# A change to a kernel

A Trainium2 kernel in raw Bass. Each change is traced through the code before it is run; then its result is given, and at the end why.

## The inputs

From the reference program:

~~~python
D_MODEL = 1024
BATCH = 1
SEQ = 256
DEPTH = 1
RET_WIDTH = D_MODEL
RET_HEADS = 8
RET_HEAD_DIM = RET_WIDTH // RET_HEADS
RET_CHUNK = 128
ROPE_BASE = 10000.0
LRU_WIDTH = D_MODEL
LRU_BLOCKS = 8
LRU_BLOCK_DIM = LRU_WIDTH // LRU_BLOCKS
LRU_C = 8.0
CONV_WIDTH = 4
MIX_WIDTH = RET_WIDTH + LRU_WIDTH
IN_SPLITS = (RET_WIDTH, 2 * RET_WIDTH, 3 * RET_WIDTH, 4 * RET_WIDTH, 4 * RET_WIDTH + LRU_WIDTH)
IN_WIDTH = 4 * RET_WIDTH + 2 * LRU_WIDTH
NORM_EPS = 1e-6
DEPTH_2 = 2
CTX_LEN = 256
GRID_W = 64
N_BRANCH = 3
BRANCH_W = D_MODEL // 2
HEAD_DIM = 64
ML_HEADS = 4
ML_HEAD_DIM = BRANCH_W // ML_HEADS
ML_CHUNK = 64
GQA_HEADS = BRANCH_W // HEAD_DIM
GQA_KV_HEADS = 2
GQA_GROUP = GQA_HEADS // GQA_KV_HEADS
NA_HEADS = BRANCH_W // HEAD_DIM
NA_WIN_R = 8
NA_WIN_C = 16
Q_BLOCK = 128
ROPE_THETA = 10000.0
FFN_DIM = ((8 * D_MODEL // 3 + 127) // 128) * 128
CONV_K = 3
EPS = 1e-6
IN_SPLITS_2 = tuple(sum(IN_SIZES[:i + 1]) for i in range(len(IN_SIZES) - 1))
def setup_inputs(seed=0):
    out = dict(first_inputs(seed))
    for name, value in second_inputs(seed + 1).items():
        if name != "x":
            out[name + "_2"] = value
    return out
def setup_inputs(seed=0):
    import zlib
    import numpy as np
    out = dict(_drawn_inputs(seed))
    spreads = {}
    factors = {'conv_b': 2.829,
     'gate_a_b': 34.225,
     'gate_x_b': 23.445,
     'g_post_ffn_2': 2.762,
     'g_ml_out_2': 3.097,
     'g_q_2': 8.0,
     'g_k_2': 8.0,
     'na_rpb_2': 25.557,
     'conv_b_2': 5.458}
    for name, (base, spread) in spreads.items():
        noise = np.random.default_rng([zlib.crc32(name.encode()), seed]).standard_normal(out[name].shape)
        drawn = base * np.exp(spread * noise) if base else spread * noise
        out[name] = jnp.asarray(drawn.astype(out[name].dtype))
    for name, factor in factors.items():
        out[name] = (out[name] * factor).astype(out[name].dtype)
    return out
~~~

## The kernel

This version passes the check below. Parts that the changes do not touch are left out, as marked.

~~~python
from contextlib import ExitStack
import numpy as np
import concourse.bass as bass
from concourse import mybir
F32 = mybir.dt.float32
F32R = mybir.dt.float32r
ACT = mybir.ActivationFunctionType
ALU = mybir.AluOpType
AX = mybir.AxisListType
P = 128
D = 1024
KD = D // P
T = 256
NT = T // P
TT = 2 * T
COLS = 512
KP = 2
RING = 4
RET_EVERY, RET_SKIP, GA_EVERY, ML_EVERY, GA_SKIP, GATE_EVERY = 4, 2, 1, 1, 6, 2
NA_EVERY, NA_SKIP = (2, 1.8), (18, 8)
MOD_BLOCKS = 6 * D // P
MOD_SLOTS, EARLY_MODS, EARLY_SLOTS = 2, 16, 4
BOTH_MODS = 2 * KD
EPS = 1e-6
HEADS = 8
MH = 4
AH = 8
HD = 64
BW = 512
FF = 2816
FB = FF // P
GRID = 64
WIN = 16
LAYERS = 2
NEG = -1e30
BIAS_SLOTS = 6
BIASES = 2 * AH
GATE_ROWS = 36
KV_COLS = 2 * P + 4 * MH
_VEC = [("norm_in_g", 8), ("conv_w", 32), ("conv_b", 8), ("gate_a_b", 8), ("gate_x_b", 8), ("lambda", 8)]
for _l in range(LAYERS):
    _VEC += [(f"b_mod{_l}", 48), (f"g_pre_mix{_l}", 8), (f"g_post_mix{_l}", 8), (f"g_pre_ffn{_l}", 8),
             (f"g_post_ffn{_l}", 8), (f"g_ml{_l}", 4), (f"ffn_w{_l}", 3 * 2 * FB), (f"ffn_b{_l}", 2 * FB),
             (f"i_bias{_l}", 1), (f"f_bias{_l}", 1)]
VAT, NV = {}, 0
for _n, _w in _VEC:
    VAT[_n] = NV
    NV += _w
_TAB = [("ident", 128), ("causal", 128), ("anticausal", 128), ("window", 64), ("rope_cos", 2 * HD),
        ("rope_sin", 2 * HD)]
TAT, NTAB = {}, 0
for _n, _w in _TAB:
    TAT[_n] = NTAB
    NTAB += _w
def ml_ranges(d, s, first):
    tiles = [t for t in range(first, 4) if ml_allowed(d, s, t)]
    out = []
    for t in tiles:
        if out and out[-1][1] == t * P:
            out[-1] = (out[-1][0], (t + 1) * P)
        else:
            out.append((t * P, (t + 1) * P))
    return out
def ml_allowed(d, s, t):
    if d == 0:
        return t >= s
    return s < 2 <= t or (s // 2 == t // 2 and s >= t)
def chunk(name, l, first, end, tiles=KD):
    return [(name, l, c, k) for c in range(first, end) for k in range(0, tiles, KP)]
def stream():
    out = chunk("w_in", 0, 0, 12)
    for first, end in ((KD, 2 * KD), (0, KD // 2), (KD // 2, KD)):
        for c in range(2):
            out += [("w_out", 0, c, k) for k in range(first, end, KP)]
    for l in range(LAYERS):
        out += chunk("w_in_2", l, 0, 9)
        out += chunk("w_in_2", l, 9, 11) + chunk("w_branch", l, 0, 2, BW // P)
        for b in (1, 2):
            for half in range(2):
                out += chunk("w_in_2", l, 9 + 2 * b + half, 10 + 2 * b + half)
                out += chunk("w_branch", l, 2 * b + half, 2 * b + half + 1, BW // P)
        out += chunk("w_out_2", l, 0, 2)
        out += chunk("w_up", l, 0, FB // 2)
        out += chunk("w_down", l, 0, 2, FB)
    return out
def piece(name, l, c):
    return stream().index((name, l, c, 0))
NPIECES = len(stream())
USED_COLS = [KV_COLS if name == "w_in_2" and c == 0 else COLS for name, _, c, _ in stream()]
FIRST_MERGE = stream().index(("w_in_2", 0, 9, 0))
WARM = 24
LAST_OUT = stream().index(("w_out", 0, 0, KD // 2))
FIRST_GA = stream().index(("w_in_2", 0, 3, 0))
# ... lines 94 to 100 stand in the diff
        at += [FIRST_MERGE + first + 4 + 2 * i // 3 for i in range(6)]
    for c in range(FB // 2):
        at += [FIRST_UP + 4 * c + 5 + i for i in range(2 if c < 4 else 4)]
    at += [FIRST_DOWN + 4 + i for i in range(4)]
    return at
def mod_place(m):
    if m < EARLY_MODS:
        return m % EARLY_SLOTS, m // EARLY_SLOTS + 1, m - EARLY_SLOTS if m >= EARLY_SLOTS else None
    n = m - EARLY_MODS
    slot = n % MOD_SLOTS
    return slot, EARLY_MODS // EARLY_SLOTS + n // MOD_SLOTS + 1, m - MOD_SLOTS if n >= MOD_SLOTS else m - EARLY_SLOTS
def build(nc, wst, mods_in, c_in, x_in, ctx_in, vec_in, tab_in, rot_in, decay_in, gatew_in, rowg_in, gout_in, bias_in, out, plan,
          planning):
    es = ExitStack()
    base = (nc.sbuf_base + 31) // 32 * 32
    KB = 1024
    def sb(name, shape, at, dt=F32):
        return nc.alloc_sbuf_tensor_at(name, shape, dt, offset=base + int(at))
    resid = [sb("resid_c", [P, NT, D], 0), sb("resid_x", [P, NT, D], 8 * KB)]
    hT_hi = sb("hT_hi", [P, 2, KD, T], 16 * KB, F32R)
    hT_lo = sb("hT_lo", [P, 2, KD, T], 32 * KB, F32R)
    w_raw = sb("w_raw", [P, RING, KP * COLS], 48 * KB)
    w_hi = sb("w_hi", [P, RING, KP, COLS], 64 * KB, F32R)
    w_lo = sb("w_lo", [P, RING, KP, COLS], 80 * KB, F32R)
    R = 96 * KB
    C = R + 88.0625 * KB
    decay = sb("decay", [P, HEADS, T], 0)
    xT_hi = sb("xT_hi", [P, KD, T], 16 * KB, F32R)
    xT_lo = sb("xT_lo", [P, KD, T], 24 * KB, F32R)
    gatew = sb("gatew", [P, 2, HEADS, P], 32 * KB)
    xc = sb("xc", [P, HEADS, T], 40 * KB)
    mix_hi = sb("mix_hi", [P, 2 * KD, T], R, F32R)
    mix_lo = sb("mix_lo", [P, 2 * KD, T], R + 16 * KB, F32R)
    lru_r = sb("lru_r", [P, HEADS, T], R)
    lru_i = sb("lru_i", [P, HEADS, T], R + 16 * KB)
    qT = sb("qT", [P, HEADS, T], R + 32 * KB)
    kT = sb("kT", [P, HEADS, T], R + 40 * KB)
    v1 = sb("v1", [P, NT, D], R + 48 * KB)
    sg = sb("sg", [P, NT, D], R + 56 * KB)
    glT = sb("glT", [P, HEADS, T], R + 73 * KB)
    rot = sb("rot", [P, 2, T], R + 81 * KB)
    rot_tmp = sb("rot_tmp", [P, 2, T], R + 83 * KB)
    sT = sb("sT", [P, 2, 3 * P], R + 85 * KB)
    xn1 = sb("xn1", [P, NT, D], R + 32 * KB)
    mod_w3 = sb("mod_w3", [P, D], R + 68 * KB)
    gout_row = sb("gout_row", [P, D], R + 64 * KB)
    S = R
    ntmp_low = sb("ntmp_low", [P, 4, TT], S)
    o_mix = sb("o_mix", [P, 2 * NT, D], S)
    merged = sb("merged", [P, KD, TT], S)
    aq = sb("aq", [P, 2 * NT, BW], S)
    ak = sb("ak", [P, 2 * NT, P], S + 8 * KB)
    kdup = sb("kdup", [P, 2 * NT, 2 * P], S + 10 * KB)
    ml_w = sb("ml_w", [P, 2, 2 * NT, TT], S)
    mqT = sb("mqT", [P, MH, TT], R + 16 * KB)
    mkT = sb("mkT", [P, MH, TT], R + 24 * KB)
    mv = sb("mv", [P, 2 * NT, MH, P + 1], R + 32 * KB)
    zo = sb("zo", [P, 2 * NT, BW], R + 40.0625 * KB)
    gprob = sb("gprob", [P, 4, TT], R + 48.0625 * KB)
    ptmp = sb("ptmp", [P, 4, TT], R + 48.0625 * KB)
    gqT_hi = sb("gqT_hi", [P, 4, TT], R + 56.0625 * KB, F32R)
    y_ga = sb("y_ga", [P, 4, TT], R + 56.0625 * KB)
    gkT_hi = sb("gkT_hi", [P, 2, TT], R + 64.0625 * KB, F32R)
    gqT_lo = sb("gqT_lo", [P, 4, TT], R + 72.0625 * KB, F32R)
    gkT_lo = sb("gkT_lo", [P, 2, TT], R + 80.0625 * KB, F32R)
    av = sb("av", [P, 2 * NT, P], R + 68.0625 * KB)
    nqT_hi = sb("nqT_hi", [P, 4, TT], R + 64.0625 * KB, F32R)
    y_na = sb("y_na", [P, 4, TT], R + 64.0625 * KB)
    nkT_hi = sb("nkT_hi", [P, 4, TT], R + 72.0625 * KB, F32R)
    nkT_lo = sb("nkT_lo", [P, 4, TT], 0, F32R)
    nv = sb("nv", [P, 2 * NT, BW], R + 80.0625 * KB)
    junk_nv = sb("junk_nv", [P, D], R + 84.0625 * KB)
    mg_hi = sb("mg_hi", [P, 4, TT], R + 72.0625 * KB, F32R)
    mg_lo = sb("mg_lo", [P, 4, TT], R + 80.0625 * KB, F32R)
    yT_hi = sb("yT_hi", [P, 4, TT], R + 16 * KB, F32R)
    yT_lo = sb("yT_lo", [P, 4, TT], R + 24 * KB, F32R)
    nbias = sb("nbias", [P, BIAS_SLOTS, 4, GRID], R + 32 * KB)
    nprob = sb("nprob", [P, 4, TT], R + 40.0625 * KB)
    fT_hi = sb("fT_hi", [P, FB, TT], R, F32R)
    fT_lo = sb("fT_lo", [P, FB, TT], R + 44 * KB, F32R)
    o_ffn = [sb("o_ffn_c", [P, NT, D], 24 * KB), sb("o_ffn_x", [P, NT, D], 40 * KB)]
    at = [C]
# ... lines 183 to 200 left out
    att = small("att", [P, 4, 4])
# ... lines 202 to 213 left out
    bnst = sb("bnst", [P, 4, 8], rows_at + 128)
# ... lines 215 to 382 left out
    ret_var = Counter("ret_var")
# ... lines 384 to 396 left out
    signals = (acol_ready, blank_ready, gates_clear, gates_ready, ak_raw, ak_ready, aq_ready, bias_used, conv_done, conv_mid, conv_ready, exp_done,
# ... lines 398 to 401 left out
               qk_root, qk_ss, resid_ready, ret_hi, ret_root, ret_var, ret_y, root_ready, rows_ready, xT_hi_ready,
# ... lines 403 to 411 left out
    def take(pe, key, pool="rot"):
# ... lines 413 to 433 left out
        last = l == LAYERS - 1
# ... lines 435 to 451 left out
        def tell(self, counter, key):
            inc = counter.next(key)
            self.at = counter.name, counter.n
            return inc
# ... lines 456 to 459 left out
        def last(self):
            return by_name[self.at[0]], self.at[1]
        def mark(self, counter, key):
            plan[(counter.name, key)] = self.at
    A, W = Steps("act_chain"), Steps("dve_chain")
    with nc.Block() as block:
# ... lines 466 to 519 left out
        def _(pe):
# ... lines 521 to 605 left out
            def ret_out(h):
                pe.wait_ge(*drained_at(("rs", h)))
                ps = take(pe, ("ro", h), "ret")
# ... lines 609 to 612 left out
                mm.then_inc(*filled(("ro", h)))
# ... lines 614 to 958 left out
        def _(act):
# ... lines 960 to 970 left out
            def ahead(key):
                split_hi(plan.get(("filled", key), (0, 0, 0, 0))[3] + RING - 1)
# ... lines 973 to 1036 left out
            def ret_sqrt(h):
                ahead(("ro", h))
                act.wait_ge(*ret_var.at(h))
                a.activation(bnst[:, h % 2, 6:8], bnst[:, 2 + h % 2, 0:2], ACT.Sqrt).then_inc(*A.tell(ret_root, h))
# ... lines 1041 to 1176 left out
            for l in range(LAYERS):
# ... lines 1178 to 1205 left out
                def attention(kind, y, prob):
                    def exponential(h, t):
# ... lines 1208 to 1216 left out
                        a.activation(prob[:, prob_of(h, t), 0:keys(t)], psum((kind, "s", l, h, t))[:, 0:keys(t)], ACT.Exp,
                                     bias=att[:, h % 4, 0:1], accum_out=ss[:, 32 + t % 2 * AH + h:33 + t % 2 * AH + h])\
# ... lines 1219 to 1436 left out
        def _(dve):
            v = nc.vector
            lo_done = [0]
            def split_lo(upto):
                while lo_done[0] < min(upto, NPIECES):
                    p = lo_done[0]
                    dve.wait_ge(hi_ready, p + 1)
                    used = slice(0, USED_COLS[p])
                    v.tensor_tensor(w_lo[:, p % RING, :, used], w_raw[:, p % RING, :].rearrange("p (k n) -> p k n", k=KP)[:, :, used],
                                    w_hi[:, p % RING, :, used].bitcast(F32), ALU.subtract).then_inc(lo_ready, 1)
                    lo_done[0] += 1
            def ahead(key, more=0):
                split_lo(plan.get(("filled", key), (0, 0, 0, 0))[3] + RING - 1 + more)
            v.memset(onrm[:, 0, 0:P], 0.0).then_inc(*W.tell(blank_ready, 0))
            v.memset(zero[:], 0.0).then_inc(*W.next())
            v.memset(eps[:], EPS).then_inc(*W.tell(eps_ready, 0))
# ... lines 1453 to 1470 left out
                                           xT_hi[:, k, :].bitcast(F32), ALU.mult, ALU.subtract)\
                        .then_inc(*(W.drain(("xT", g)) if j else W.next()))
                W.mark(xT_ready, g)
            split_lo(RING)
            dve.wait_ge(*lam_ready.at(0))
            v.tensor_scalar(lam[:, 3, :], V("lambda", 0, HEADS), -1.0, 0.0, ALU.mult, ALU.max).then_inc(*W.next())
            dve.wait_ge(*W.last())
            v.tensor_tensor(lam[:, 2, :], lam[:, 2, :], lam[:, 3, :], ALU.add).then_inc(*W.next())
            dve.wait_ge(*W.last())
            v.tensor_scalar(lam[:, 0, :], lam[:, 2, :], -8.0, None, ALU.mult).then_inc(*W.next())
            v.tensor_scalar(lam[:, 1, :], lam[:, 2, :], -16.0, None, ALU.mult).then_inc(*W.tell(lam_scaled, 0))
            after = mod_after()
            def modulations():
                for m in range(LAYERS * MOD_BLOCKS):
                    l, j = divmod(m, MOD_BLOCKS)
                    sets = 2 if l == 0 or j < BOTH_MODS else 1
                    split_lo(after[m] - 1)
                    slot, count, _ = mod_place(m)
                    dve.wait_ge(mod_loaded[slot], 16 * count)
                    if m:
                        dve.wait_ge(mod_used, m)
                    for s in range(sets):
                        w = mod_slot[slot]
                        product = w if s == sets - 1 else junk_of_mod(m)
                        mm = v.scalar_tensor_tensor(product, w, 1.0, c_rows[:, s, :], ALU.mult, ALU.mult,
                                                    accum_out=modT[:, l, j, s:s + 1])
                        mm.then_inc(*(W.next() if s < sets - 1 else (mod_used, 1)))
                        yield
            mods = modulations()
            def mod_ops(n):
                for _ in range(n):
                    next(mods, None)
            def mod_bias(l, j0, j1, sets, done):
                dve.wait_ge(mod_used, done)
                b = V(f"b_mod{l}", j0, j1 - j0).unsqueeze(2).to_broadcast([P, j1 - j0, sets])
                v.tensor_tensor(modT[:, l, j0:j1, 0:sets], modT[:, l, j0:j1, 0:sets], b, ALU.add).then_inc(*W.next())
            def rotate(key, dst, b, rotated, tk):
                ahead(key)
                dve.wait_ge(*swapped.at(key))
                dve.wait_ge(rot_loaded, 16)
                ps = psum(key)[:].rearrange("p (b t) -> p b t", b=2)
                v.tensor_tensor(rot_tmp[:], ps, rot[:, 0, :].unsqueeze(1).to_broadcast([P, 2, T]), ALU.mult).then_inc(*W.drain(key))
                v.tensor_tensor(dst[:, b:b + 2, :], dst[:, b:b + 2, :], rot[:, 1, :].unsqueeze(1).to_broadcast([P, 2, T]), ALU.mult)\
                    .then_inc(*W.next())
                dve.wait_ge(*W.last())
                v.tensor_tensor(dst[:, b:b + 2, :], dst[:, b:b + 2, :], rot_tmp[:], ALU.add).then_inc(*W.tell(rotated, tk))
                dve.wait_ge(*W.last())
            def conv_pair(i):
                key = (("in", i // 2), i % 2)
                ahead(key)
                dve.wait_ge(*taps_begun.at(i))
                for j in range(3):
                    if j:
                        dve.wait_ge(*W.last())
                    late = 3 - j
                    for n in (2 * i, 2 * i + 1):
                        ps = psum(key)[:, n % 2 * T:n % 2 * T + T - late]
                        v.scalar_tensor_tensor(xc[:, n, late:T], ps, V("conv_w", 8 * j + n), xc[:, n, late:T], ALU.mult, ALU.add)\
                            .then_inc(*(W.drain(key) if j == 2 and n % 2 else W.next()))
                for n in (2 * i, 2 * i + 1):
                    W.mark(conv_ready, n)
            def ret_decay(h):
                key = ("rs", h)
                ahead(key)
                dve.wait_ge(*filled_at(key))
                ps = psum(key)
                if h >= 2:
                    ahead(("ro", h - 2))
                    dve.wait_ge(*filled_at(("ro", h - 2)))
                v.tensor_tensor(sT[:, h % 2, 0:T], ps[:, 0:T], decay[:, h, :], ALU.mult).then_inc(*W.next())
                v.tensor_tensor(sT[:, h % 2, T:T + P], ps[:, T:T + P], decay[:, h, 0:P], ALU.mult).then_inc(*W.drain(key))
            def ret_stats(h):
                key = ("ro", h)
                ahead(key)
                dve.wait_ge(*filled_at(key))
                ps = psum(key)
                for t in range(NT):
                    v.bn_stats(bnst[:, t, 0:6], ps[:, t * P:(t + 1) * P]).then_inc(*W.next())
                    dve.wait_ge(*W.last())
                    v.bn_aggr(att[:, 2 * (h % 2) + t, 0:2], bnst[:, t, 0:6]).then_inc(*W.next())
# ... lines 1551 to 1561 stand in the diff
                if h >= 2:
                    ahead(("ry", h - 2))
                    dve.wait_ge(*filled_at(("ry", h - 2)))
                for t in range(NT):
                    v.tensor_scalar(onrm[:, h % 2, t * P:(t + 1) * P], ps[:, t * P:(t + 1) * P], mu[:, t:t + 1],
                                    bnst[:, 2 + h % 2, 2 + t:3 + t], ALU.subtract, ALU.mult)\
                        .then_inc(*(W.drain(key) if t == NT - 1 else W.next()))
            def ret_gate(h):
                dve.wait_ge(*W.last())
                o = onrm[:, h % 2, :].rearrange("p (t c) -> p t c", t=NT)
                v.tensor_tensor(o, o, sg[:, :, h * P:(h + 1) * P], ALU.mult).then_inc(*W.tell(ret_y, h))
            def ret_lo(h):
                ahead(("ry", h))
                dve.wait_ge(*ret_hi.at(h))
                v.tensor_tensor(mix_lo[:, h, :], psum(("ry", h))[:, 0:T], mix_hi[:, h, :].bitcast(F32), ALU.subtract)\
                    .then_inc(*W.drain(("ry", h)))
            def rotated(c, dst, ready, i):
                for g in range(2):
                    rotate((("in", c), g), dst, 2 * (i + g), ready, i + g)
            def lru_input(n):
                ahead(("gate", n))
                dve.wait_ge(*drained_at(("gate", n)))
                v.tensor_tensor(lru_i[:, n, :], lru_i[:, n, :], xc[:, n, :], ALU.mult).then_inc(*W.tell(lru_ix, n))
            def lru_gating(n):
                ahead((("in", 6 + n // 4), n % 4 // 2))
                dve.wait_ge(*drained_at((("in", 6 + n // 4), n % 4 // 2)))
                v.tensor_tensor(xc[:, n, :], xc[:, n, :], glT[:, n, :], ALU.mult).then_inc(*W.tell(lru_gated, n))
            def lru_lo(n):
                dve.wait_ge(*lru_hi.at(n))
                v.tensor_tensor(mix_lo[:, HEADS + n, :], xc[:, n, :], mix_hi[:, HEADS + n, :].bitcast(F32), ALU.subtract)\
                    .then_inc(*W.tell(lru_y, n))
            def lru_scan(n):
                dve.wait_ge(*lru_a.at(n))
                v.tensor_tensor_scan(xc[:, n, :], lru_r[:, n, :], lru_i[:, n, :], 0.0, ALU.mult, ALU.add).then_inc(*W.next())
            split_lo(RING + 1)
            dve.wait_ge(*c_ready.at(0))
            mod_ops(2)
            split_lo(6)
            for i in range(2):
                conv_pair(i)
                split_lo(8 + i)
            mod_ops(2)
            split_lo(10)
            for i in range(2, 4):
                conv_pair(i)
                split_lo(10 + i)
            mod_ops(2)
            rotated(2, qT, q_ready, 0)
            split_lo(15)
            mod_ops(2)
            split_lo(16)
            for n in range(4):
                lru_input(n)
            mod_ops(2)
            rotated(3, kT, k_ready, 0)
            split_lo(20)
            for n in range(4, HEADS):
                lru_input(n)
            mod_ops(2)
            split_lo(23)
            mod_ops(2)
# ... lines 1623 to 1647 stand in the diff
            lru_scan(4)
            ret_decay(3)
            lru_scan(5)
            ret_norm(2)
            ret_gate(2)
            ret_lo(1)
            for n in (6, 7):
                lru_scan(n)
            dve.wait_ge(*W.last())
            split_lo(32)
            for n in range(4):
                lru_gating(n)
            ret_norm(3)
            ret_gate(3)
            ret_lo(2)
            for n in range(4):
                lru_lo(n)
            split_lo(35)
            ret_lo(3)
            split_lo(36)
            for n in range(4, HEADS):
                lru_gating(n)
            for n in range(4, HEADS):
                lru_lo(n)
            mod_ops(2)
            split_lo(37)
            mod_ops(2)
            split_lo(38)
            rotated(8, qT, q_ready, 2)
            split_lo(40)
            mod_ops(2)
            split_lo(41)
            mod_ops(2)
            rotated(9, kT, k_ready, 2)
            split_lo(44)
            mod_ops(2)
            ret_decay(4)
            mod_ops(2)
            ret_decay(5)
            ret_norm(4)
            ret_decay(6)
            ret_norm(5)
            for g in range(2):
                ahead((("in", 11), g))
                dve.wait_ge(*drained_at((("in", 11), g)))
            ret_gate(4)
            ret_gate(5)
            ret_decay(7)
            ret_norm(6)
            ret_gate(6)
            ret_lo(4)
            ret_norm(7)
            ret_gate(7)
# ... lines 1701 to 1707 stand in the diff
                pre = V(f"g_pre_{which}{l}", 0, KD)
                dve.wait_ge(*W.last())
                n = 2 if l == 0 or which == "mix" else 1
                v.tensor_scalar(scol[:, :, 0:n], modT[:, l, 8 * (o + 1):8 * (o + 2), 0:n], 1.0, None, ALU.add).then_inc(*W.next())
                dve.wait_ge(*W.last())
                v.tensor_tensor(scol[:, :, 0:n], scol[:, :, 0:n], pre.unsqueeze(2).to_broadcast([P, KD, n]), ALU.mult)\
                    .then_inc(*W.next())
            def post_gains(l, which):
                o = 0 if which == "mix" else 3
                dve.wait_ge(*W.last())
                g_post = V(f"g_post_{which}{l}", 0, KD)
                n = 2 if l == 0 else 1
                v.tensor_tensor(gcol[:, :, 0:n], modT[:, l, 8 * (o + 2):8 * (o + 3), 0:n],
                                g_post.unsqueeze(2).to_broadcast([P, KD, n]), ALU.mult).then_inc(*W.tell(gcol_ready, (l, which)))
            def norm_diag(l, which, t):
                dve.wait_ge(*root_ready.at((l, which, t)))
                v.reciprocal(ss[:, 4 + t:5 + t], rs[:, 56 + t:57 + t]).then_inc(*W.next())
                dve.wait_ge(*W.last())
                v.tensor_scalar(diag[:, t, :], ident, ss[:, 4 + t:5 + t], None, ALU.mult)\
                    .then_inc(*W.tell(diag_ready, (l, which, t)))
            def norm_tmp(l, which, gi, p):
                o = 0 if which == "mix" else 3
                key = ("nT", l, which, gi, p)
                of = groups(l, which)[gi]
                dve.wait_ge(*filled_at(key))
                s = 1 - of[0] // 2
                tmp = ntmp_pair(l, which, gi, p)
                for j in range(2):
                    k = 2 * p + j
                    v.tensor_scalar(tmp[:, j, :], psum(key)[:, j * len(of) * P:(j + 1) * len(of) * P], scol[:, k, s:s + 1],
                                    modT[:, l, 8 * o + k, s:s + 1], ALU.mult, ALU.add)\
                        .then_inc(*(W.drain(key) if j else W.next()))
                W.mark(hT_tmp_ready, (l, which, gi, p))
            def norm_lo(l, which, gi, p):
                dve.wait_ge(*hT_hi_ready.at((l, which, gi, p)))
                v.tensor_tensor(normed_pair(hT_lo, l, which, gi, p), ntmp_pair(l, which, gi, p),
                                normed_pair(hT_hi, l, which, gi, p).bitcast(F32), ALU.subtract)\
                    .then_inc(*W.tell(hT_ready, (l, which, gi, p)))
            def norm_second(l, which):
                for p in range(KD // 2):
                    norm_tmp(l, which, 1, p)
                    if p:
                        norm_lo(l, which, 1, p - 1)
                norm_lo(l, which, 1, KD // 2 - 1)
            v.memset(acol[:], 0.0).then_inc(*W.tell(gates_clear, 0))
            norm_gains(0, "mix")
            for t in range(NT):
                norm_diag(0, "mix", t)
            split_lo(LAST_OUT)
            for p in range(KD // 2):
                norm_tmp(0, "mix", 0, p)
                if p < 2:
                    split_lo(LAST_OUT + 1 + p)
                norm_lo(0, "mix", 0, p)
                if p >= 2:
                    split_lo(LAST_OUT + 1 + p)
            for t in range(NT):
                for c in range(2):
                    key = (("out", c), t)
                    ahead(key)
                    if t and c:
                        split_lo(LAST_OUT + 8)
                    dve.wait_ge(*filled_at(key))
                    r = resid[1][:, t, c * COLS:(c + 1) * COLS]
                    v.tensor_tensor(r, psum(key)[:], r, ALU.add).then_inc(*W.drain(key))
                W.mark(h1_ready, t)
                if t == 0:
                    dve.wait_ge(gout_loaded, 16)
                dve.wait_ge(*root_ready.at(("b1out", t)))
                v.reciprocal(rs[:, 2 + t:3 + t], rs[:, t:t + 1]).then_inc(*W.next())
                dve.wait_ge(*W.last())
                v.scalar_tensor_tensor(resid[1][:, t, :], resid[1][:, t, :], rs[:, 2 + t:3 + t], gout_row[:],
                                       ALU.mult, ALU.mult).then_inc(*W.tell(resid_ready, (0, "mix", 2 + t)))
                split_lo(LAST_OUT + 5)
                norm_diag(0, "mix", 2 + t)
            norm_second(0, "mix")
            def post(l, which, w, tts, gains, nxt):
                split_lo(piece("w_out_2" if which == "mix" else "w_down", l, 1) + RING - 1)
                dve.wait_ge(gain_loaded, 16 * gain_loads(l, which))
                if nxt is not None:
# ... lines 1788 to 1796 left out
                for g, t in enumerate(tts):
# ... lines 1798 to 1807 left out
                    v.tensor_tensor(ss[:, 24 + t:25 + t], ss[:, 8 + 2 * t:9 + 2 * t], ss[:, 9 + 2 * t:10 + 2 * t], ALU.add)\
# ... lines 1809 to 1820 left out
                    v.scalar_tensor_tensor(r, o, ss[:, 28 + t:29 + t], r, ALU.mult, ALU.add)\
# ... lines 1822 to 1836 left out
            for l in range(LAYERS):
# ... lines 1838 to 1848 left out
                for g, t in enumerate(q_tts):
# ... lines 1850 to 1854 left out
                    v.tensor_reduce(ss[:, 8 + 8 * t:16 + 8 * t], sq.rearrange("p (h d) -> p h d", h=AH), AX.X, ALU.add)\
# ... lines 1856 to 1861 left out
                v.tensor_reduce(ss[:, 40:48], sq.rearrange("p (h d) -> p h d", h=AH), AX.X, ALU.add).then_inc(*W.next())
                dve.wait_ge(*W.last())
                v.tensor_scalar(ss[:, 8:48], ss[:, 8:48], 1.0 / HD, EPS, ALU.mult, ALU.add).then_inc(*W.tell(qk_ss, l))
# ... lines 1865 to 1871 left out
                def heads(a_, n, ts, col, which, upto=0):
# ... lines 1873 to 1900 left out
                    v.tensor_tensor(a_[:, 2:4, :], a_[:, 2:4, :], gprob[:, 0:2, 0:n * HD], ALU.add).then_inc(*W.next())
# ... lines 1902 to 1904 left out
                if l == 0:
                    ones = [ident[:, o:o + 64].rearrange("p (d r) -> p d r", d=2)[:, :, 0:MH] for o in (0, 64)]
                    v.tensor_tensor(sel[:], ones[0], ones[1], ALU.add).then_inc(*W.next())
                def load_bias(i):
# ... lines 1909 to 1911 left out
                    v.tensor_tensor(b_, b_, tab[:, TAT["window"]:TAT["window"] + GRID].unsqueeze(1).to_broadcast([P, 4, GRID]),
                                    ALU.add).then_inc(*W.next())
                def attention(kind, prob):
# ... lines 1915 to 1918 left out
                    def maxes(h, t):
# ... lines 1920 to 1923 left out
                        if kind == "na" and t >= 2:
# ... lines 1925 to 1928 left out
                            v.tensor_tensor(sc, sc, nbias[:, i % BIAS_SLOTS, :, :], ALU.add).then_inc(*W.tell(bias_used, (l, i)))
                            dve.wait_ge(*W.last())
                        v.tensor_reduce(att[:, h % 4, 0:1], ps[:, 0:keys(t)], AX.X, ALU.max, negate=True)\
# ... lines 1932 to 1977 left out
                def gate_rows():
# ... lines 1979 to 1990 left out
                    v.tensor_tensor_scan(rows[fwd, 3, :], rows[fwd, 2, :], zeros(fwd, TT), 0.0, ALU.add, ALU.add)\
                        .then_inc(*W.next())
                    yield
                    v.tensor_tensor_scan(rows[bwd, 3, 0:T][:, ::-1], rows[bwd, 2, 0:T][:, ::-1], zeros(bwd, T), 0.0, ALU.add, ALU.add)\
# ... lines 1995 to 1997 left out
                    v.tensor_tensor_scan(rows[bwd, 3, T:TT][:, ::-1], rows[bwd, 2, T:TT][:, ::-1], zeros(bwd, T),
                                         rows[bwd, 3, 0:1], ALU.add, ALU.add).then_inc(*W.next())
# ... lines 2000 to 2025 left out
                for u, _ in enumerate(attention("ga", gprob)):
                    next(rows_steps, None)
                    if l == 0 and 10 <= u < 33 and u % 3:
                        mod_ops(1)
# ... lines 2030 to 2040 left out
                def ml_exponents(h, d, s):
# ... lines 2042 to 2056 left out
                    for n, (u0, u1, masked) in enumerate(ops):
                        fin = n == len(ops) - 1
                        src, dst = psum(key)[:, u0:u1], ml_w[:, d, s, u0:u1]
                        ins = (v.scalar_tensor_tensor(dst, src, ac, mask, ALU.add, ALU.min) if masked
                               else v.tensor_scalar(dst, src, ac, 0.0, ALU.add, ALU.min))
# ... lines 2062 to 2075 left out
                def ml_norm(h, d):
                    for g in range(len(q_tts) // 2):
# ... lines 2078 to 2093 left out
                        for j in range(2):
# ... lines 2095 to 2098 left out
                            else:
                                v.scalar_tensor_tensor(dst, ps[:, j, 0:P], rs[:, 50 + j:51 + j], dst, ALU.mult, ALU.add)\
# ... lines 2101 to 2126 left out
                for t in q_tts:
# ... lines 2128 to 2131 left out
                    v.tensor_reduce(ss[:, 8 + 4 * t:12 + 4 * t], mkT[:, 0, :].rearrange("p (h e) -> p h e", h=MH),
                                    AX.X, ALU.add).then_inc(*W.next())
                    dve.wait_ge(*W.last())
                v.tensor_scalar(ss[:, 8:24], ss[:, 8:24], 1.0 / P, EPS, ALU.mult, ALU.add).then_inc(*W.tell(ml_ss, l))
# ... lines 2136 to 2164 left out
                def merge(b, beside=None):
                    per = 512 // nq
                    banks = 4 // per
                    def gate_slots(half):
                        for n in range(KD // KP * banks):
                            if beside:
                                beside.slot()
                            if l == 0 and (n % 4 != 3 if b or half else n % 4 == 3):
                                mod_ops(1)
# ... lines 2174 to 2208 left out
                def branch(b, half, g, per):
# ... lines 2210 to 2217 left out
                    if b == 0:
                        v.scalar_tensor_tensor(m, m, 1.0, ps, ALU.add, ALU.mult).then_inc(*W.drain(key))
                    else:
                        v.scalar_tensor_tensor(gate, gate, 1.0, ps, ALU.add, ALU.mult).then_inc(*W.drain(key))
                        dve.wait_ge(*W.last())
                        v.tensor_tensor(m, m, gate, ALU.add).then_inc(*W.tell(gate_used, (l, b, half, g)))
# ... lines 2224 to 2232 left out
                for c in range(FB // 2 + lag):
                    for g in range(4 // per if c < FB // 2 else 0):
                        key = (("up", l, c), g)
                        ahead(key)
                        if not last:
                            mod_ops(1)
                        dve.wait_ge(*conv_mid.at((l, c, g)))
                        for tap in (0, 2):
                            if tap == 2:
                                dve.wait_ge(*W.last())
                            for j in range(per):
# ... lines 2244 to 2248 left out
                                v.scalar_tensor_tensor(dst, src, V(f"ffn_w{l}", tap * 2 * FB + blk), dst, ALU.mult, ALU.add)\
# ... lines 2250 to 2262 left out
                if not last:
                    mod_ops(4)
# ... lines 2265 to 2403 left out
~~~

## The check

Each version is built for the chip and then run in the instruction-level simulator with its race detector on. The run must end, and the outputs must be finite and agree with the reference within bounds. A version can fail by a data race, a semaphore race, a deadlock, NaN or inf, wrong values, a read of memory that it has not written, or a refusal by the build. The simulator fills memory that was never written with NaN and refuses most reads of bytes that still belong to an earlier tile. The race detector takes semaphore waits and drains, with what follows from them, as order. Queue order serves between TensorE's matmuls and transposes, except in the row-tile case below; on another engine it does not order a compute instruction's write after an earlier compute instruction's read, whatever the distance. It also counts as data races, when nothing orders them, two engines on one PSUM bank and 32-partition quadrant, reads included; two matmuls from different row tiles of one tiling mode into one bank and quadrant; and two Pool instructions in which different Q7 cores both read or both write the same 16 partitions, the cores being counted from each operand's start partition. A wait on an engine's compute instruction covers its earlier compute instructions. Most reads of SBUF or PSUM bytes last written under another tensor's name are refused, padding included.

## Change 1, to the kernel above

~~~diff
--- before.py
+++ after.py
@@ -94,7 +94,7 @@
 FIRST_DOWN = stream().index(("w_down", 0, 0, 0))
 FIRST_UP = stream().index(("w_up", 0, 0, 0))
 def mod_after():
-    at = [5, 6, 7, 9, 12, 15, 18, 21, 24, 27, 30, 34, 37, 40, 42, 44]
+    at = [5, 6, 7, 9, 12, 15, 18, 21, 24, 27, 30, 38, 40, 42, 44, 46]
     at += [FIRST_GA + 7 + 3 * i // 4 for i in range(8)]
     at += [FIRST_MERGE + 4, FIRST_MERGE + 6]
     for first in (4, 12, 18, 24, 30):
@@ -1551,11 +1551,16 @@
                 dve.wait_ge(*W.last())
                 return key
             def ret_norm(h):
-                key = ret_stats(h)
+                ret_var_of(h)
+                ret_normed(h)
+            def ret_var_of(h):
+                ret_stats(h)
+                v.tensor_scalar(bnst[:, 2 + h % 2, 0:2], att[:, 2 * (h % 2):2 * (h % 2) + 2, 1], EPS, None, ALU.add)\
+                    .then_inc(*W.tell(ret_var, h))
+            def ret_normed(h):
+                key = ("ro", h)
                 ps = psum(key)
                 mu = att[:, 2 * (h % 2):2 * (h % 2) + 2, 0]
-                v.tensor_scalar(bnst[:, 2 + h % 2, 0:2], att[:, 2 * (h % 2):2 * (h % 2) + 2, 1], EPS, None, ALU.add)\
-                    .then_inc(*W.tell(ret_var, h))
                 dve.wait_ge(*ret_root.at(h))
                 v.reciprocal(bnst[:, 2 + h % 2, 2:4], bnst[:, h % 2, 6:8]).then_inc(*W.next())
                 dve.wait_ge(*W.last())
@@ -1623,25 +1628,20 @@
             dve.wait_ge(*lru_e2.at(HEADS - 1))
             v.tensor_scalar(xc[:], xc[:], 1.0, -1.0, ALU.min, ALU.mult).then_inc(*W.tell(lru_clamped, 0))
             split_lo(24)
-            mod_ops(2)
-            split_lo(25)
-            mod_ops(2)
-            split_lo(26)
             dve.wait_ge(decay_loaded, 16)
             ret_decay(0)
+            split_lo(26)
+            ret_decay(1)
+            ret_var_of(0)
             dve.wait_ge(*lru_mult.at(0))
             v.tensor_tensor(lru_i[:], lru_i[:], xc[:], ALU.mult).then_inc(*W.next())
-            dve.wait_ge(*W.last())
-            ret_decay(1)
-            ret_norm(0)
-            for n in range(3):
-                lru_scan(n)
+            ret_normed(0)
             for g in range(2):
-                ahead((("in", 5), g))
                 dve.wait_ge(*drained_at((("in", 5), g)))
             ret_gate(0)
             ret_decay(2)
-            lru_scan(3)
+            for n in range(4):
+                lru_scan(n)
             ret_norm(1)
             ret_gate(1)
             ret_lo(0)
@@ -1701,7 +1701,7 @@
             ret_lo(5)
             ret_lo(6)
             ret_lo(7)
-            mod_ops(2)
+            mod_ops(6)
             mod_bias(0, 0, 16, 2, 16)
             def norm_gains(l, which):
                 o = 0 if which == "mix" else 3
~~~

### Trace

1. The diff, in order.
 - `mod_after`: entries 11 to 15 go from 34, 37, 40, 42, 44 to 38, 40, 42, 44, 46. This touches the load points of the modulation blocks and `split_lo(after[m] - 1)`.
 - `ret_norm` is split into `ret_var_of` and `ret_normed` (`bnst`, `att`, `ret_var`, `ret_root`, bank `("ro", h)`).
 - Two `mod_ops(2)` and `split_lo(25)` go. `split_lo(26)` now follows `ret_decay(0)`.
 - `ret_decay(1)` and `ret_var_of(0)` come before the `lru_mult` wait. The wait after the `lru_i` multiply goes. Scans 0 to 2 move behind `ret_decay(2)`. `ahead((("in", 5), g))` goes.
 - The last `mod_ops(2)` becomes `mod_ops(6)`.

2. Block count. For l = 0, `sets` is 2, so `mod_ops(2)` is one block. Before the hunk the calls do m = 0, 1, 2, 3, 4, 5, 6. The two removed calls did m = 7 and 8. After the gating, the calls are: after `split_lo(36)`, after 37, after 40, after 41, after 44, and after `ret_decay(4)`. They now do m = 7, 8, 9, 10, 11, 12. The final `mod_ops(6)` does 13, 14, 15. That makes 16 blocks before `mod_bias(0, 0, 16, 2, 16)`, which waits for `mod_used` 16. The count agrees.

3. Do the later consumptions block the loader? `mod_place` gives m in 4..15 the slot m % 4 and predecessor m - 4. The loader is left out; the conservative reading is that load m is queued just before piece `at[m]` and waits there for m - 4.
 - m = 7, 8, 9, 10 (pieces 21, 24, 27, 30) need m = 3, 4, 5, 6, all used before `split_lo(24)`.
 - m = 11 at piece 38 needs m = 7, used after `split_lo(36)`, which needs pieces 0 to 35. Pieces 0 to 37 are available.
 - m = 12 at 40 needs m = 8, used after `split_lo(37)`.
 - m = 13 at 42 needs m = 9, used after `split_lo(40)`. Before it `rotated(8)` calls `ahead` for chunk 8, pieces 32 to 35, so at most 36 + 3 = 39.
 - m = 14 at 44 needs m = 10, after `split_lo(41)`.
 - m = 15 at 46 needs m = 11, after `split_lo(44)` and `rotated(9)`, whose `ahead` is at most 40 + 3 = 43.
 Under the old entry 34, m = 11 would have waited for m = 7 while DVE needed piece 35, so the table change goes with the move.

4. Could ACT need piece 38 before m = 7 is used? Its `split_hi` takes the same RING - 1 lead. For chunk 8 that can reach 39, hence piece 38, and `lru_lo(7)` waits for `lru_hi` from ACT. Whether ACT drains chunk 8 before `lru_hi(7)`, and whether load 11 stands before or after the pieces in flight, is in lines left out. `split_lo(after[m] - 1)` lets loads run to piece `after[m] + 2`, which suggests a later load point, but that is not printed. This stays an open risk.

5. Do the blocks' own `split_lo` calls block? For m = 15 it is `split_lo(45)`. Before it, `ret_gate(4)` is preceded by `ahead((("in", 11), g))`; chunk 11 is pieces 44 to 47, so 45 is already passed. For m = 11 it is `split_lo(37)` after `split_lo(44)`: no work. Loads 13 to 15 do not depend on anything after `ret_lo(7)`: their predecessors 9, 10 and 11 are used earlier. Blocks 16 and 17 replace 12 and 13, and their entries start at `FIRST_GA + 7`, far later than `mod_bias`.

6. Does the late use of slots overwrite live bytes? `mod_w3` is R + 68 to 72 KiB; `sg` ends at 64, `gout_row` spans 64 to 68, and `glT` starts at 73. No printed ret-phase buffer meets it. Other slots and `junk_of_mod` are left out, as is what gates the `gout_row` DMA. The final position already held m = 15, so slot 3 and `c_rows` were read there before; slots 1 and 2 (m = 13, 14) at that place cannot be settled from printed lines.

7. The split of `ret_norm`. `ret_stats(0)` ends with `dve.wait_ge(*W.last())`, so `att` is complete before the `tensor_scalar` reads column 1. That writes `bnst[:, 2, 0:2]` and tells `ret_var`. ACT waits on it and writes `bnst[:, 0, 6:8]`, and `ret_normed` waits on `ret_root`. The reciprocal writes `bnst[:, 2, 2:4]`, followed by a wait. `mu` is `att[:, 0:2, 0]`, untouched by the multiply that now stands between. `ps = psum(key)` is fetched after `key = ("ro", h)` is set, and the bank is not released until `W.drain(key)` in `ret_normed`. For h ≥ 1 the emitted sequence is unchanged.

8. The removed wait after the multiply. `lru_i[:]` is written, then `ret_normed(0)` issues the reciprocal and `dve.wait_ge(*W.last())`. A wait on a later DVE instruction covers earlier ones, so scan 0 reads a finished `lru_i`, and its write to `xc` follows the multiply's read of `xc` through the same wait. The Trainium skill's Vector page warns that the pipeline drain does not make a same-engine read-after-write safe; here the semaphore does it.

9. Can the earlier retention work deadlock with `lru_mult`? DVE now needs `("rs", 1)` and `("ro", 0)` filled before the multiply. ACT's `lru_mult` follows `lru_clamped`, which DVE tells before `split_lo(24)`, so the printed dependence does not need the multiply. `ret_sqrt(0)` needs `ret_var`, told before the wait on `lru_mult`. Whichever order ACT uses for the two, both inputs have been given. That question closes.

10. The removed `ahead` for chunk 5. Its pieces are 20 to 23, and `split_lo(26)` stands before, so PE has every low half it needs. Hi splits there can go on to piece 29, since raw slot 29 % 4 is freed by piece 25. At most one split of lead is lost. `ret_decay(2)` follows with its own `ahead`. `sT[:, 0]` reuse by head 2 is still guarded by `filled_at(("ro", 0))`.

11. Scans 0 to 3 after `ret_decay(2)`. Each waits for `lru_a.at(n)`, and its first reader, `lru_gating`, comes after the `dve.wait_ge(*W.last())` behind scans 6 and 7. No printed wait on another engine names a scan.

12. Weighing. The slot recurrence closes for all of m = 7 to 15, the statistics split keeps its waits, and the removed wait is replaced by the one inside `ret_normed(0)`. The riskiest new access is scan 0's read of `lru_i`, closed by the wait after the reciprocal. What remains is a possible hang around load 11 or a slot or junk overlap in unprinted lines. The forecast is a pass.

Verdict before the run: it passes the check (chance of passing: 75 in 100).

### Result

The version passed the check. It also gave the right result on a Trainium2 chip.

## Why change 1 passed

A near version deadlocked:

~~~text
DeadlockException: Deadlock detected!
simulate(): machine quiescent with 14 timeline(s) still parked — deadlock:
  Core 0: ACT waits for SP, SP waits for DVE, DVE waits for ACT.
  Core 0: ACT is stuck at I-12200 (EventSemaphore, just before kernel.py:968): raw_loaded3 (Sem119) is 128 and must be >= 144. SP I-247 (DMACopy, kernel.py:498) would add 16, but comes 1 instruction after I-245, where SP is stuck; 80 more instructions would add to it.
  Core 0: SP is stuck at I-245 (DMACopy, kernel.py:517): mod_used (Sem146) is 7 and must b
~~~

From that version to this one:

~~~diff
--- before.py
+++ after.py
@@ -95,5 +95,5 @@
 FIRST_UP = stream().index(("w_up", 0, 0, 0))
 def mod_after():
-    at = [5, 6, 7, 9, 12, 15, 18, 21, 24, 27, 30, 34, 37, 40, 42, 44]
+    at = [5, 6, 7, 9, 12, 15, 18, 21, 24, 27, 30, 38, 40, 42, 44, 46]
     at += [FIRST_GA + 7 + 3 * i // 4 for i in range(8)]
     at += [FIRST_MERGE + 4, FIRST_MERGE + 6]
~~~

The removed `mod_ops(2)` pair used to consume blocks 7 and 8 before `split_lo(26)`. Block 7 is now consumed only after `split_lo(36)`, which needs pieces 0 to 35. Block 11 shares slot 3 with block 7, since `mod_place` returns `m - EARLY_SLOTS` as its predecessor, so its load must wait for `mod_used` 8.

The near version kept entry 34 for block 11. The message has SP stuck with `mod_used` at 7: blocks 0 to 6 are used and block 7 is not. The needed value is cut off; 8 follows from the code. ACT waits for `raw_loaded3` 144, the ninth load of ring slot 3, which is piece 3 + 4 × 8 = 35. That load, I-247, stands behind I-245 on SP. DVE waits for ACT, likely at `split_lo(36)`, with block 7 behind it.

Entry 38 places the wait after piece 35, so the cycle opens. The later entries 40, 42, 44, 46 follow consumptions behind `split_lo` 37, 40, 41 and 44. The deciding rule, that a queue holds later loads behind a blocked one, is shown by the message. The removed wait after the `lru_i` multiply is covered by `dve.wait_ge(*W.last())` after the reciprocal in `ret_normed(0)`.

The trace in hindsight. The forecast was right. Step 3 decided it: "m = 11 would have waited for m = 7 while DVE needed piece 35" is the cycle that the near version's message reports, with `mod_used` at 7 as step 2 counts and `raw_loaded3` 144 as piece 35. Step 3 took a conservative reading of the left-out loader. Steps 4 and 6 stayed open on left-out lines. The pass settles step 4's possible hang at load 11 for this version, and step 6's overlap doubt as far as the check sees it; the chip run gave the right result too. Whether the other four moved entries were each needed is not run.

To carry over. When work that frees a load slot is moved later on its engine, recompute for each reuse of that slot whether the waiting load stands in its queue before a load that the freeing work itself needs.
